# Final stage of the seven-product FFN down projection: PSUM accumulation-group flags, and the interleaving of the last product with the final row normalisation

A Trainium2 kernel in Tile, reviewed for correctness before it was run.

## The reference

~~~python
import math
import jax, jax.numpy as jnp
from jax import lax
import numpy as np
D_MODEL = 1024
BATCH = 1
SEQ = 1024
DEPTH = 1
DEC_BATCH = 8
DEC_SEQ = 1
PAST_LEN = 4096
PAGE_SIZE = 128
GDN_HEADS = 8
GDN_DK = 128
GDN_DV = 128
GDN_CONV = 4
GDN_CHUNK = 64
GDN_QK = GDN_HEADS * GDN_DK
GDN_V = GDN_HEADS * GDN_DV
GDN_CONV_CH = 2 * GDN_QK + GDN_V
SWA_Q_HEADS = 16
SWA_KV_HEADS = 4
SWA_GROUP = SWA_Q_HEADS // SWA_KV_HEADS
SWA_HD = 64
SWA_Q = SWA_Q_HEADS * SWA_HD
SWA_KV = SWA_KV_HEADS * SWA_HD
WINDOW = 128
D_FF = 2816
FFN_CONV = 3
IN_WIDTHS = (GDN_CONV_CH, GDN_V, GDN_HEADS, GDN_HEADS, SWA_Q, SWA_KV, SWA_KV, D_MODEL, D_MODEL)
IN_WIDTH = GDN_CONV_CH + GDN_V + 2 * GDN_HEADS + SWA_Q + 2 * SWA_KV + 2 * D_MODEL
EPS = 1e-6
kernel_name = "hybrid_gdn_swa_convffn_adaln_step"
def _rmsnorm(x, w):
    xf = x.astype(jnp.float32)
    y = xf * lax.rsqrt(jnp.mean(xf * xf, axis=-1, keepdims=True) + EPS)
    return (y * w.astype(jnp.float32)).astype(x.dtype)
def _l2norm(x):
    return x * lax.rsqrt(jnp.sum(x * x, axis=-1, keepdims=True) + EPS)
def _adaln(c, w_mod, b_mod):
    m = jax.nn.silu(c) @ w_mod + b_mod
    return jnp.split(m[:, None, :], 6, axis=-1)
def _split_in(z):
    parts, o = [], 0
    for w_ in IN_WIDTHS:
        parts.append(z[..., o:o + w_])
        o += w_
    return parts
def _causal_dwconv(x_ext, w, n_out):
    width = w.shape[0]
    return sum(w[j] * x_ext[:, j:j + n_out] for j in range(width))
def _gdn_features(qkv_conv, beta_raw, a_raw, a_log, dt_bias):
    f32 = jnp.float32
    B_, L = qkv_conv.shape[:2]
    act = jax.nn.silu(qkv_conv).astype(f32)
    q = act[..., :GDN_QK].reshape(B_, L, GDN_HEADS, GDN_DK)
    k = act[..., GDN_QK:2 * GDN_QK].reshape(B_, L, GDN_HEADS, GDN_DK)
    v = act[..., 2 * GDN_QK:].reshape(B_, L, GDN_HEADS, GDN_DV)
    q = _l2norm(q) * (GDN_DK ** -0.5)
    k = _l2norm(k)
    beta = jax.nn.sigmoid(beta_raw.astype(f32))
    g = -jnp.exp(a_log.astype(f32)) * jax.nn.softplus(a_raw.astype(f32) + dt_bias.astype(f32))
    return q, k, v, beta, g
def _gdn_chunked(q, k, v, beta, g):
    f32 = jnp.float32
    B_, L = q.shape[:2]
    C = GDN_CHUNK
    N = L // C
    def blk(t):
        return jnp.moveaxis(t.reshape((B_, N, C) + t.shape[2:]), 3, 1)
    q, k, v, beta, g = blk(q), blk(k), blk(v), blk(beta), blk(g)
    decay = jnp.cumsum(g, axis=-1)
    idx = jnp.arange(C)
    tril = idx[:, None] >= idx[None, :]
    strict = idx[:, None] > idx[None, :]
    diff = decay[..., :, None] - decay[..., None, :]
    gam = jnp.where(tril, jnp.exp(jnp.where(tril, diff, 0.0)), 0.0)
    kb = k * beta[..., None]
    m = jnp.where(strict, jnp.einsum('bhnik,bhnjk->bhnij', kb, k) * gam, 0.0)
    eye = jnp.eye(C, dtype=f32)
    t_inv = lax.linalg.triangular_solve(eye + m, jnp.broadcast_to(eye, m.shape),
                                        left_side=True, lower=True, unit_diagonal=True)
    u = jnp.einsum('bhnij,bhnjv->bhniv', t_inv, v * beta[..., None])
    w = jnp.einsum('bhnij,bhnjk->bhnik', t_inv, kb * jnp.exp(decay)[..., None])
    a_intra = jnp.where(tril, jnp.einsum('bhnik,bhnjk->bhnij', q, k) * gam, 0.0)
    q_dec = q * jnp.exp(decay)[..., None]
    k_dec = k * jnp.exp(decay[..., -1:] - decay)[..., None]
    last = jnp.exp(decay[..., -1])
    xs = tuple(jnp.moveaxis(t, 2, 0) for t in (u, w, a_intra, q_dec, k_dec, last))
    def step(S, inp):
        u_n, w_n, a_n, qd_n, kd_n, last_n = inp
        v_new = u_n - jnp.einsum('bhck,bhkv->bhcv', w_n, S)
        o = jnp.einsum('bhck,bhkv->bhcv', qd_n, S) + jnp.einsum('bhij,bhjv->bhiv', a_n, v_new)
        S = S * last_n[..., None, None] + jnp.einsum('bhck,bhcv->bhkv', kd_n, v_new)
        return S, o
    S0 = jnp.zeros((B_, GDN_HEADS, GDN_DK, GDN_DV), f32)
    S, o = lax.scan(step, S0, xs)
    o = jnp.transpose(o, (1, 0, 3, 2, 4)).reshape(B_, L, GDN_HEADS, GDN_DV)
    return o, S
def _gdn_recurrent(q, k, v, beta, g, S0):
    xs = tuple(jnp.moveaxis(t, 1, 0) for t in (q, k, v, beta, g))
    def step(S, inp):
        q_t, k_t, v_t, b_t, g_t = inp
        S = S * jnp.exp(g_t)[..., None, None]
        delta = (v_t - jnp.einsum('bhk,bhkv->bhv', k_t, S)) * b_t[..., None]
        S = S + jnp.einsum('bhk,bhv->bhkv', k_t, delta)
        return S, jnp.einsum('bhk,bhkv->bhv', q_t, S)
    S, o = lax.scan(step, S0.astype(jnp.float32), xs)
    return jnp.moveaxis(o, 0, 1), S
def _gdn_out(o, gate, w):
    B_, L = o.shape[:2]
    on = o * lax.rsqrt(jnp.mean(o * o, axis=-1, keepdims=True) + EPS) * w.astype(jnp.float32)
    gf = jax.nn.silu(gate.astype(jnp.float32)).reshape(B_, L, GDN_HEADS, GDN_DV)
    return (on * gf).reshape(B_, L, GDN_V).astype(gate.dtype)
def _sink_attention(qg, kb, vb, mask, sinks):
    s = jnp.einsum('...qhgd,...khd->...hgqk', qg, kb).astype(jnp.float32) * (SWA_HD ** -0.5)
    s = jnp.where(mask, s, -jnp.inf)
    sink = jnp.broadcast_to(sinks.astype(jnp.float32).reshape(SWA_KV_HEADS, SWA_GROUP, 1, 1),
                            s.shape[:-1] + (1,))
    p = jax.nn.softmax(jnp.concatenate([s, sink], axis=-1), axis=-1)[..., :-1]
    return jnp.einsum('...hgqk,...khd->...qhgd', p.astype(vb.dtype), vb)
def _swa_banded(qg, k, v, sinks):
    B_, L = qg.shape[:2]
    nb = L // WINDOW
    qb = qg.reshape(B_, nb, WINDOW, SWA_KV_HEADS, SWA_GROUP, SWA_HD)
    def band(t):
        tp = jnp.concatenate([jnp.zeros_like(t[:, :WINDOW]), t], axis=1)
        tp = tp.reshape(B_, nb + 1, WINDOW, SWA_KV_HEADS, SWA_HD)
        return jnp.concatenate([tp[:, :-1], tp[:, 1:]], axis=2)
    blocks = jnp.arange(nb)[:, None]
    qabs = blocks * WINDOW + jnp.arange(WINDOW)[None, :]
    kabs = (blocks - 1) * WINDOW + jnp.arange(2 * WINDOW)[None, :]
    d = qabs[:, :, None] - kabs[:, None, :]
    mask = (d >= 0) & (d < WINDOW) & (kabs[:, None, :] >= 0)
    o = _sink_attention(qb, band(k), band(v), mask[None, :, None, None], sinks)
    return o.reshape(B_, L, SWA_Q)
def _layer(x, c, lp, st):
    B_, L, _ = x.shape
    sh1, sc1, gt1, sh2, sc2, gt2 = _adaln(c, lp['w_mod'], lp['b_mod'])
    h = _rmsnorm(x, lp['norm1_w']) * (1 + sc1) + sh1
    qkv, gdn_gate, beta_raw, a_raw, sq, sk, sv, ga, gb = _split_in(h @ lp['w_in'])
    if st is None:
        conv_prev = jnp.zeros((B_, GDN_CONV - 1, GDN_CONV_CH), qkv.dtype)
    else:
        conv_prev = st['gdn_conv'].astype(qkv.dtype)
    qkv_ext = jnp.concatenate([conv_prev, qkv], axis=1)
    new_gdn_conv = qkv_ext[:, -(GDN_CONV - 1):]
    q, k, v, beta, g = _gdn_features(_causal_dwconv(qkv_ext, lp['gdn_conv_w'], L),
                                     beta_raw, a_raw, lp['gdn_a_log'], lp['gdn_dt_bias'])
    if st is None:
        o_a, S = _gdn_chunked(q, k, v, beta, g)
    else:
        o_a, S = _gdn_recurrent(q, k, v, beta, g, st['gdn_S'])
    y_a = _gdn_out(o_a, gdn_gate, lp['gdn_onorm_w']) @ lp['w_gdn_out']
    qg = sq.reshape(B_, L, SWA_KV_HEADS, SWA_GROUP, SWA_HD)
    kk = sk.reshape(B_, L, SWA_KV_HEADS, SWA_HD)
    vv = sv.reshape(B_, L, SWA_KV_HEADS, SWA_HD)
    if st is None:
        o_b = _swa_banded(qg, kk, vv, lp['swa_sinks'])
        new_k, new_v = kk[:, -WINDOW:], vv[:, -WINDOW:]
    else:
        kc = jnp.concatenate([st['k'].astype(kk.dtype), kk], axis=1)
        vc = jnp.concatenate([st['v'].astype(vv.dtype), vv], axis=1)
        qpos = WINDOW + jnp.arange(L)
        kpos = jnp.arange(WINDOW + L)
        d = qpos[:, None] - kpos[None, :]
        mask = (d >= 0) & (d < WINDOW)
        o_b = _sink_attention(qg, kc, vc, mask[None, None, None], lp['swa_sinks']).reshape(B_, L, SWA_Q)
        new_k, new_v = kc[:, -WINDOW:], vc[:, -WINDOW:]
    y_b = o_b @ lp['w_swa_out']
    mix = (jax.nn.sigmoid(ga) * y_a + jax.nn.sigmoid(gb) * y_b) @ lp['w_o']
    x = x + gt1 * mix
    h2 = _rmsnorm(x, lp['norm2_w']) * (1 + sc2) + sh2
    gate = h2 @ lp['w_ffn_gate']
    up = h2 @ lp['w_ffn_up']
    if st is None:
        ffn_prev = jnp.zeros((B_, FFN_CONV - 1, D_FF), gate.dtype)
    else:
        ffn_prev = st['ffn_conv'].astype(gate.dtype)
    gate_ext = jnp.concatenate([ffn_prev, gate], axis=1)
    new_ffn_conv = gate_ext[:, -(FFN_CONV - 1):]
    gc = _causal_dwconv(gate_ext, lp['ffn_conv_w'], L) + lp['ffn_conv_b']
    x = x + gt2 * ((jax.nn.silu(gc) * up) @ lp['w_ffn_down'])
    return x, (S.astype(x.dtype), new_gdn_conv, new_k, new_v, new_ffn_conv)
def setup_inputs(seed: int = 0) -> dict:
    key = jax.random.key(seed)
    ks = jax.random.split(key, 32)
    f32 = jnp.float32
    D = D_MODEL
    def nrm(k, shape, s=1.0):
        return jax.random.normal(k, shape, f32) * s
    dt = jnp.exp(jax.random.uniform(ks[12], (DEPTH, GDN_HEADS), f32, math.log(1e-3), math.log(1e-1)))
    return {
        'x_prompt': nrm(ks[0], (BATCH, SEQ, D)),
        'x_sample': nrm(ks[1], (DEC_BATCH, DEC_SEQ, D)),
        'c_prompt': nrm(ks[2], (BATCH, D)),
        'c_sample': nrm(ks[3], (DEC_BATCH, D)),
        'state_gdn_S': nrm(ks[4], (DEPTH, DEC_BATCH, GDN_HEADS, GDN_DK, GDN_DV), 0.1),
        'state_gdn_conv': nrm(ks[5], (DEPTH, DEC_BATCH, GDN_CONV - 1, GDN_CONV_CH)),
        'cache_swa_k': nrm(ks[6], (DEPTH, DEC_BATCH, WINDOW, SWA_KV_HEADS, SWA_HD)),
        'cache_swa_v': nrm(ks[7], (DEPTH, DEC_BATCH, WINDOW, SWA_KV_HEADS, SWA_HD)),
        'state_ffn_conv': nrm(ks[8], (DEPTH, DEC_BATCH, FFN_CONV - 1, D_FF)),
        'w_mod': nrm(ks[9], (DEPTH, D, 6 * D), 0.5 * D ** -0.5),
        'b_mod': nrm(ks[10], (DEPTH, 6 * D), 0.02),
        'norm1_w': 1.0 + nrm(ks[11], (DEPTH, D), 0.05),
        'norm2_w': 1.0 + nrm(ks[13], (DEPTH, D), 0.05),
        'w_in': nrm(ks[14], (DEPTH, D, IN_WIDTH), D ** -0.5),
        'gdn_conv_w': nrm(ks[15], (DEPTH, GDN_CONV, GDN_CONV_CH), GDN_CONV ** -0.5),
        'gdn_a_log': jnp.log(jax.random.uniform(ks[16], (DEPTH, GDN_HEADS), f32, 1.0, 16.0)),
        'gdn_dt_bias': dt + jnp.log(-jnp.expm1(-dt)),
        'gdn_onorm_w': 1.0 + nrm(ks[17], (DEPTH, GDN_DV), 0.05),
        'w_gdn_out': nrm(ks[18], (DEPTH, GDN_V, D), GDN_V ** -0.5),
        'swa_sinks': nrm(ks[19], (DEPTH, SWA_Q_HEADS)),
        'w_swa_out': nrm(ks[20], (DEPTH, SWA_Q, D), SWA_Q ** -0.5),
        'w_o': nrm(ks[21], (DEPTH, D, D), D ** -0.5),
        'w_ffn_gate': nrm(ks[22], (DEPTH, D, D_FF), D ** -0.5),
        'w_ffn_up': nrm(ks[23], (DEPTH, D, D_FF), D ** -0.5),
        'ffn_conv_w': nrm(ks[24], (DEPTH, FFN_CONV, D_FF), FFN_CONV ** -0.5),
        'ffn_conv_b': nrm(ks[25], (DEPTH, D_FF), 0.02),
        'w_ffn_down': nrm(ks[26], (DEPTH, D_FF, D), D_FF ** -0.5),
        'final_norm_w': 1.0 + nrm(ks[27], (D,), 0.05),
    }
def reference(x_prompt, x_sample, c_prompt, c_sample, state_gdn_S, state_gdn_conv, cache_swa_k,
              cache_swa_v, state_ffn_conv, w_mod, b_mod, norm1_w, norm2_w, w_in, gdn_conv_w,
              gdn_a_log, gdn_dt_bias, gdn_onorm_w, w_gdn_out, swa_sinks, w_swa_out, w_o,
              w_ffn_gate, w_ffn_up, ffn_conv_w, ffn_conv_b, w_ffn_down, final_norm_w):
    xp, xs = x_prompt, x_sample
    new_p = [[] for _ in range(5)]
    new_s = [[] for _ in range(5)]
    for l in range(DEPTH):
        lp = dict(w_mod=w_mod[l], b_mod=b_mod[l], norm1_w=norm1_w[l], norm2_w=norm2_w[l],
                  w_in=w_in[l], gdn_conv_w=gdn_conv_w[l], gdn_a_log=gdn_a_log[l],
                  gdn_dt_bias=gdn_dt_bias[l], gdn_onorm_w=gdn_onorm_w[l], w_gdn_out=w_gdn_out[l],
                  swa_sinks=swa_sinks[l], w_swa_out=w_swa_out[l], w_o=w_o[l],
                  w_ffn_gate=w_ffn_gate[l], w_ffn_up=w_ffn_up[l], ffn_conv_w=ffn_conv_w[l],
                  ffn_conv_b=ffn_conv_b[l], w_ffn_down=w_ffn_down[l])
        st = dict(gdn_S=state_gdn_S[l], gdn_conv=state_gdn_conv[l], k=cache_swa_k[l],
                  v=cache_swa_v[l], ffn_conv=state_ffn_conv[l])
        xp, sp = _layer(xp, c_prompt, lp, None)
        xs, ss = _layer(xs, c_sample, lp, st)
        for i in range(5):
            new_p[i].append(sp[i])
            new_s[i].append(ss[i])
    y_prompt = _rmsnorm(xp, final_norm_w)
    y_sample = _rmsnorm(xs, final_norm_w)
    gS_p, gc_p, k_p, v_p, f_p = [jnp.stack(a) for a in new_p]
    gS_s, gc_s, k_s, v_s, f_s = [jnp.stack(a) for a in new_s]
    return (y_prompt, y_sample, gS_p, gS_s, gc_p, gc_s, k_p, k_s, v_p, v_s, f_p, f_s)
_drawn_inputs = setup_inputs
def setup_inputs(seed=0):
    import zlib
    import numpy as np
    out = dict(_drawn_inputs(seed))
    spreads = {}
    factors = {'gdn_onorm_w': 8.0, 'swa_sinks': 8.0, 'ffn_conv_b': 8.0}
    for name, (base, spread) in spreads.items():
        noise = np.random.default_rng([zlib.crc32(name.encode()), seed]).standard_normal(out[name].shape)
        drawn = base * np.exp(spread * noise) if base else spread * noise
        out[name] = __import__('jax').numpy.asarray(drawn.astype(out[name].dtype))
    for name, factor in factors.items():
        out[name] = (out[name] * factor).astype(out[name].dtype)
    return out
~~~

## The kernel before

This version deadlocked:

~~~text
DeadlockException: Deadlock detected!
Tile wv_3029_23677 (needed by I-23678, InstMatmult from kernel.py::154) is waiting for a slot of tag 'wv' of pool 'q7' (bufs=2); all of that tag's slots are held by wv_3022_23626, wv_3023_23627.
Tile wy_3034_23698 (needed by I-23700, InstMatmult from kernel.py::154) is waiting for a slot of tag 'wy' of pool 'q7' (bufs=2); all of that tag's slots are held by wy_3031_23684, wy_3033_23697.
If the tiles on a line above must be live at the same time, raise bufs= for their tag or give some of them another tag.
  line 1742, in kernel: with _tile.TileContext(nc, schedule_with_timeline_sim=True) as tc:
~~~

Parts that the change does not touch are left out, as marked.

~~~python
from contextlib import ExitStack, nullcontext
from itertools import chain, islice
import concourse.bass as bass
import concourse.tile as tile
from concourse import mybir
from concourse.masks import make_identity
from concourse._compat import with_exitstack
F32 = mybir.dt.float32
F32R = mybir.dt.float32r
U32 = mybir.dt.uint32
AF = mybir.ActivationFunctionType
ALU = mybir.AluOpType
AX = mybir.AxisListType
PSUM = bass.MemoryType.PSUM
DRAM = bass.MemoryType.DRAM
P = 128
NP = 1024
NS = 8
NT = NP + NS
KC = 8
H = 8
NCH = 8
FT = 22
CONV_W = 3072
EPS = 1e-6
NEG = -1e30
PARTS = [(0, 384), (384, 384), (768, 264)]
QUARTERS = [(0, 256), (256, 256), (512, 260), (772, 260)]
HALF = [(0, 512), (512, 520)]
QW = 260
KEPT = {"ident", "ones", "mhalf", "phalf", "vecs", "fcw", "mT", "a2"}
COL_GATE, COL_BETA, COL_SQ = 3072, 4096, 4112
COL_SK, COL_SV, COL_GA, COL_GB = 5136, 5392, 5648, 6672
# ... lines 34 to 49 left out
class Step:
    def __init__(self, ctx, tc, I, O):
# ... lines 52 to 63 left out
        self.filler, self.ahead, self.fill_psum = iter(()), False, self.pmf
        self.steps, self.at, self.every = [], 0, 1
    def pool(self, name, bufs, space=None, ctx=None, side=None):
        kw = {} if space is None else {"space": space}
        if side:
            kw["side"] = side
        if space != DRAM:
            kw["reuse_waits"] = "tile"
        return (ctx or self.ctx).enter_context(self.tc.tile_pool(name=name, bufs=bufs, **kw))
    def t(self, pool, shape, tag, dt=F32, bufs=None):
        self.n += 1
        bufs = self.bufs.setdefault((id(pool), tag), bufs)
        kw = {} if bufs is None else {"bufs": bufs}
        return pool.tile(shape, dt, tag=tag, name=f"{tag}_{self.n}", **kw)
    def const(self, shape, name, dt=F32):
        pool = self.cp if name in KEPT else self.cp2
        return pool.tile(shape, dt, tag=name, name=name)
# ... lines 81 to 113 left out
    def load_w(self, src, width=P, where=None, tags=("wh", "wl"), home=None):
        pool, bufs, raws = where or self.where
        return self.load_split(pool, [P, KC, width], src.rearrange("(k p) c -> p k c", p=P), tags, bufs, raws, home)
    def win(self, col, width=P, where=None, **kw):
        return self.load_w(self.I["w_in"][0][:, col:col + width], width, where, **kw)
    def project(self, *args, **kw):
        for _ in self.project_steps(*args, **kw):
            pass
    def project_steps(self, w, X, evac, parts=(0, 1, 2), psum=None, cols=PARTS):
# ... lines 123 to 134 left out
    def spaced(self):
        if not self.steps:
            return nullcontext()
        self.at += 1
        i = min(self.at // self.every, len(self.steps))
        return self.tc.issue_after(self.steps[i - 1]) if i else nullcontext()
    def next_mm(self):
        self.turn = (self.turn + 1) % len(self.mm)
        return self.mm[self.turn]
    def mm3(self, ps, whi, wlo, xhi, xlo, first, last, **kw):
        mm = self.nc.tensor.matmul
        mm(ps, whi, xhi, start=first, stop=False, **kw)
        mm(ps, whi, xlo, start=False, stop=False, **kw)
        self.last_mm = mm(ps, wlo, xhi, start=False, stop=last, **kw).ins
    def new_parts(self):
        return [(self.t(self.b1, [P, KC, n], f"b1h{t}", F32R), self.t(self.b1, [P, KC, n], f"b1l{t}", F32R))
# ... lines 151 to 228 left out
    def token_load(self, pool, src, p, tag):
        x = self.t(pool, [P, NP], tag, bufs={"qst": 8, "raw": 2}.get(tag))
        self.x_load = self.nc.sync.dma_start(x[:p, :], src)
        return x, p
# ... lines 233 to 357 left out
    def attention(self, pool, psum):
# ... lines 359 to 367 left out
        V = self.t(pool, [P, NCH, 256], "V", bufs=1)
        self.filler, self.fill_where, self.gt = self.gates(), [self.where], (pool, "mrows")
        self.mods, self.mod_where = self.late_modulation(), (pool, (("wmh", 1), ("wml", 1), ("raw", 2), ("raw", 2)), "mrows")
        self.first = self.first_head(pool)
        w = self.early
        for t in (1, 2):
# ... lines 374 to 386 left out
        self.xrows = self.turn_rows(pool)
        next(self.xrows)
        for g in range(4):
            self.attention_group(pool, psum, g, queries[g], *keys[g // 2][g % 2], V, sink)
# ... lines 391 to 401 left out
            if g == 2:
# ... lines 403 to 408 left out
                self.sample_cache(pool, psum, kx, vx)
        for _ in self.first:
            pass
    def first_head(self, pool):
# ... lines 413 to 436 left out
    def key_pair(self, pool, i, kx):
        nc = self.nc
        KH = [self.t(pool, [P, NP], "kh", F32R, bufs=2) for _ in range(2)]
        KL = [self.t(pool, [P, NP], "kl", F32R, bufs=2) for _ in range(2)]
# ... lines 441 to 473 left out
    def attention_queries(self, pool, *tiles):
        Q = []
# ... lines 476 to 480 left out
    def attention_group(self, pool, psum, g, Q, KH, KL, V, sink):
        nc = self.nc
        for n0 in (0, 4):
# ... lines 484 to 487 left out
            for n in range(n0, n0 + 4):
                self.attention_block(pool, psum, g, n, Q, KH, KL, V, sink[:, 4 * g:4 * g + 4], ob)
                if g == 0 and n < 4:
                    for _ in range(3 if n == 3 else 2):
                        with self.tc.issue_after(self.scored.ins):
                            self.later(lambda: next(self.xrows), 50)
                if g == 3:
                    for _ in range(6):
                        with self.tc.issue_after(self.scored.ins):
                            self.later(lambda: next(self.filler), 120)
            for j in range(2):
                nc.sync.dma_start(self.ob[2 * g + j][:, n0 * P:(n0 + 4) * P], ob[:, j])
            for _ in range((2, 1, 1, 1, 2, 1, 0, 0)[2 * g + n0 // 4]):
                with self.tc.issue_after(self.x_load.ins):
                    self.later(lambda: next(self.mods), 100)
            if 2 * g + n0 // 4 == 5:
                for _ in range(3):
                    self.later(lambda: next(self.first, None), 50)
    def attention_block(self, pool, psum, g, n, Q, KH, KL, V, sink, ob):
        nc = self.nc
        E = self.t(pool, [P, 4, P], "E", bufs=3)
# ... lines 509 to 673 left out
    def delta_project(self, pa, pool, h):
        K = self.t(pool, [P, NCH, P], "K", bufs=3)
        Q = self.t(pool, [P, NCH, P], "Q", bufs=3)
        V = self.t(pool, [P, NCH, P], "v0", bufs=1)
# ... lines 678 to 690 left out
    def pieces(self, n):
        for _ in range(n):
            for _ in range(8):
                next(self.filler, None)
            yield
    def turn_rows(self, pool):
        nc, I = self.nc, self.I
        self.xT = self.t(self.dr, [KC, P, NT], "xT")
        def load(c):
# ... lines 700 to 703 left out
            return x
        chunks = range(0, NT, P)
        xs = [load(c) for c in chunks[:2]]
        yield
        for i, c in enumerate(chunks):
            w = min(P, NT - c)
            y = self.t(pool, [P, KC, P], ("wmh", "wml")[i % 2])
# ... lines 711 to 715 left out
            nc.sync.dma_start(self.xT[:, :, c:c + w].rearrange("k p n -> p k n"), y[:, :, :w])
            if i + 2 < len(chunks):
                xs.append(load(chunks[i + 2]))
            yield
    def delta_gate(self, pa, pool, h):
# ... lines 721 to 731 left out
    def delta_prepare(self, pool, psum, h):
        nc = self.nc
        K, Q, V = self.kqv[h]
        G = self.t(pool, [P, NCH, P], "G", bufs=1)
# ... lines 736 to 762 left out
        A = self.t(pool, [P, NCH, P], "A", bufs=2)
        U = G
# ... lines 765 to 786 left out
    def delta_scan(self, pool, psum, h, prep):
# ... lines 788 to 790 left out
        S = None
        self.steps, self.at, self.every = [], 0, 2
        def step(ins):
            if h + 2 >= H:
                self.steps.append(ins.ins)
        so = self.t(pool, [P, NCH], "so", bufs=2)
        f = self.t(pool, [P, NCH], "f", bufs=2)
        for n in range(NCH):
# ... lines 799 to 822 left out
            S = S2
# ... lines 824 to 845 left out
    def unit_inverse(self, pool, psum, h, U):
# ... lines 847 to 852 left out
        MR = self.t(pool, [P, 16, 16], "MR", bufs=1)
# ... lines 854 to 857 left out
        T = self.t(pool, [P, 8, 16], "T", bufs=1)
# ... lines 859 to 861 left out
        UZ = self.t(pool, [P, NCH, 64], "UZ", bufs=1)
# ... lines 863 to 881 left out
        TT = self.t(pool, [P, 2, NCH, 32], "MR", bufs=1)
# ... lines 883 to 1088 left out
    def gates(self):
# ... lines 1090 to 1094 left out
        for i, (col, dst) in enumerate(tiles):
            w, ahead = ahead or load(i), None
            def out(t, ps):
                lo, n = PARTS[t]
                s = self.t(self.gt[0], [P, 384], self.gt[1], bufs={"gt": 2, "sgx": 3}.get(self.gt[1]))[:, :n]
                nc.scalar.activation(s, ps, AF.Tanh, scale=0.5)
                nc.gpsimd.tensor_scalar(s, s, 0.5, 0.5, op0=ALU.mult, op1=ALU.add)
# ... lines 1102 to 1107 left out
    def branches(self, pool, pool2):
# ... lines 1109 to 1127 left out
        for j in range(6):
            w = self.load_w(I["w_swa_out"][0][:, j * P:(j + 1) * P])
            for t in range(3):
                if j or t == 2:
                    with self.tc.issue_after(self.last_mm):
                        next(samples, None)
                self.project(w, ob, yb_out, (t,))
        w = [self.load_w(I["w_swa_out"][0][:, j * P:(j + 1) * P]) for j in (6, 7)]
# ... lines 1136 to 1313 left out
            nc.vector.tensor_tensor(out, st[:, :m, :, 0], bc(fcw[:, 0, c0:c0 + m], 2, NS), op=ALU.mult)
            nc.vector.tensor_tensor(tmp[:, :m], st[:, :m, :, 1], bc(fcw[:, 1, c0:c0 + m], 2, NS), op=ALU.mult)
            nc.vector.tensor_tensor(out, out, tmp[:, :m], op=ALU.add)
            yield
        nc.vector.tensor_tensor(sp, sp, bc(fcw[:, 3, :], 2, NS), op=ALU.add)
    def pair_weights(self, pool, w, f, eng=None):
        raw = []
        for k in (0, 512):
            raw.append(self.t(self.pw, [P, 4, 2 * P], "raw", bufs=3))
            self.nc.sync.dma_start(raw[-1], w[k:k + 512, f * P:(f + 2) * P].rearrange("(k p) c -> p k c", p=P))
        (a0, a1), (b0, b1) = ((r[:, :, :P], r[:, :, P:]) for r in raw)
        n = [0]
        def calc(x, y, op):
            s = self.t(self.pw, [P, 4, P], "ws", bufs=3)
            (eng or self.nc.gpsimd).tensor_tensor(s, x, y, op=op)
            return s
        def put(x):
            t = self.t(self.pw if n[0] < 4 else pool, [P, 2, 4, P], f"w{n[0]}", F32R, bufs=1)
            n[0] += 1
            self.split(t[:, 0], t[:, 1], x)
            return t[:, 0], t[:, 1]
        out = [put(a0), put(b0)]
        s1 = calc(a1, b1, ALU.add)
        s2 = calc(s1, a0, ALU.subtract)
        out += [put(s2), put(s1)]
        s3 = calc(a0, a1, ALU.subtract)
        s4 = calc(b0, s2, ALU.subtract)
        return out + [put(s3), put(b1), put(s4)]
    def pair_product(self, psum, w, pairs, evac, after={}):
        nc = self.nc
        bank = lambda pl, tag, n: self.t(pl, [P, 512], tag, bufs=2)[:, :n]
        width = [QUARTERS[2 * p][1] for p in range(2)]
        x, v, y, r = {}, {}, {}, {}
        def product(ps, p, i, first=True):
            (wh, wl), (xh, xl) = w[i], self.X[p][i]
            kw = {} if first else {"skip_group_check": True}
            with self.tc.issue_after(after[i].ins) if i in after else nullcontext():
                for k in range(4):
                    self.mm3(ps, wh[:, k, :], wl[:, k, :], xh[:, k, :], xl[:, k, :], first and k == 0, k == 3, **kw)
        def keep(p, i):
            self.turn = (self.turn + 1) % KC
            r[p, i] = self.copies[:, self.turn, :width[p]]
            nc.scalar.copy(r[p, i], x[p])
        for p in pairs:
            x[p] = bank(self.pmm, "mm", width[p])
            product(x[p], p, 0)
            keep(p, 0)
        for p in pairs:
            y[p] = bank(psum, "wy", width[p])
            product(y[p], p, 1)
            evac(p, 0, 0, y[p], r[p, 0])
        for p in pairs:
            product(x[p], p, 2, False)
            keep(p, 1)
        for p in pairs:
            v[p] = bank(psum, "wv", width[p])
            product(v[p], p, 3)
        for p in pairs:
            product(x[p], p, 4, False)
            keep(p, 2)
            evac(p, 1, 1, v[p], r[p, 2])
        for p in pairs:
            product(x[p], p, 5, False)
            evac(p, 1, 0, x[p], None)
        for p in pairs:
            product(v[p], p, 6, False)
            evac(p, 0, 1, v[p], r[p, 1])
    def ffn_gate_up(self, pool, pool2, psum, f, w, first):
        nc, I = self.nc, self.I
        fcw = self.fcw
        z = [self.t(pool, [P, NT + 2], "fz", bufs=2) for _ in range(2)]
        for i in range(2):
            nc.gpsimd.memset(z[i][:, 0:2], 0.0)
        a = [self.act_tile(pool2) for _ in range(2)]
        done = {}
        def gate(p, i, q, ps, r):
            lo, n = QUARTERS[2 * p + q]
            zq = z[i][:, 2 + lo:2 + lo + n]
            if r is None:
                nc.scalar.copy(zq, ps)
            else:
                nc.vector.tensor_tensor(zq, ps, r, op=ALU.add)
            done[p, i] = done.get((p, i), 0) + 1
            if done[p, i] == 2:
                conv(p, i)
        def conv(p, i):
            c, n = HALF[p]
            e = min(c + n, NP)
            zi, ai = z[i], a[i]
            col = lambda j: fcw[:, j, f + i:f + i + 1]
            nc.vector.tensor_scalar(ai[:, c:e], zi[:, 2 + c:2 + e], col(2), col(3), op0=ALU.mult, op1=ALU.add)
            for j in (0, 1):
                nc.vector.scalar_tensor_tensor(ai[:, c:e], zi[:, j + c:j + e], col(j), ai[:, c:e],
                                               op0=ALU.mult, op1=ALU.add)
            if p:
                nc.gpsimd.tensor_copy(self.fzl[:, f + i, :], zi[:, NP:NP + 10])
                nc.vector.scalar_tensor_tensor(ai[:, NP:], zi[:, 2 + NP:], col(2), self.fsp[:, f + i, :],
                                               op0=ALU.mult, op1=ALU.add)
            th = zi[:, c:c + n]
            nc.scalar.activation(th, ai[:, c:c + n], AF.Tanh)
            nc.vector.scalar_tensor_tensor(ai[:, c:c + n], th, 1.0, ai[:, c:c + n], op0=ALU.add, op1=ALU.mult)
        if first:
            ss, r = self.norm_at
            self.pair_product(psum, w, (0,), gate, {2: ss, 4: r})
        self.pair_product(psum, w, (1,) if first else (0, 1), gate)
        w = self.pair_weights(pool, I["w_ffn_up"][0], f, nc.vector if first else None)
        def up(p, i, q, ps, r):
            lo, n = QUARTERS[2 * p + q]
            aq = a[i][:, lo:lo + n]
            if r is not None:
                nc.vector.tensor_tensor(r, ps, r, op=ALU.add)
                ps = r
            nc.vector.tensor_tensor(aq, aq, ps, op=ALU.mult)
            done[p, i] += 1
            if done[p, 0] == done[p, 1] == 4:
                self.act_operands(p, f // 2, a)
        self.down_weights(f // 2)
        self.pair_product(psum, w, (0, 1), up)
    def act_operands(self, p, g, a):
        nc = self.nc
        c, n = HALF[p][0], QUARTERS[2 * p][1]
        (a1, b1), (a2, b2) = ((x[:, c:c + n], x[:, c + n:c + 2 * n]) for x in a)
        x2, x3, x4, x5 = (self.temps[:, i * QW:i * QW + n] for i in range(4))
        minus = lambda out, x, y: nc.gpsimd.tensor_tensor(out, x, y, op=ALU.subtract)
        minus(x3, b1, a1)
        minus(x2, b2, x3)
        minus(x4, b2, b1)
        minus(x5, a2, x2)
        dst = lambda i: self.xd[i, g][:, c // 2:c // 2 + n]
        for i, x in ((0, a1), (1, a2), (6, b2)):
            nc.sync.dma_start(dst(i), x)
        nc.sync.dma_start(self.xd[2:6, g, :, c // 2:c // 2 + n].rearrange("i p n -> p i n"),
                          self.temps[:, :4 * QW].rearrange("p (i n) -> p i n", i=4)[:, :, :n])
    def down_weights(self, g):
        nc = self.nc
        w = self.temps[:, 4 * QW:4 * QW + NP].rearrange("p (r h c) -> p r h c", r=2, h=2)
        (a0, a1), (b0, b1) = ((w[:, r, h] for h in range(2)) for r in range(2))
        for c in (0, 256):
            for r in range(2):
                src = self.I["w_ffn_down"][0][(2 * g + r) * P:(2 * g + r + 1) * P, :]
                nc.sync.dma_start(w[:, r], src.rearrange("p (h c) -> p h c", h=2)[:, :, c:c + 256])
            for out, x, y, op in ((b1, a1, b1, ALU.add), (a1, a0, a1, ALU.subtract), (a0, b1, a0, ALU.subtract),
                                  (b0, b0, a0, ALU.subtract)):
                nc.gpsimd.tensor_tensor(out, x, y, op=op)
            for r in range(2):
                nc.sync.dma_start(self.wd2[r, :, g, :, c:c + 256].rearrange("h p c -> p h c"), w[:, r])
    def act_tile(self, pool):
        return self.t(pool, [P, NT], "fa", bufs=2)
    def ffn_down(self, pool, psum):
        nc, I = self.nc, self.I
        G = FT // 2
        tags = ("bmh0", "bmh2", "bml0", "bml2", "bmh1", "pk2", "bml1", "pk3", "pk6", "pk4", "pk0", "pk5", "pk1", "bmh3",
                "bml3")
        order = (0, 2, 4, 5, 3, 6, 1)
        home = {0: (0, 0), 2: (0, 1), 4: (1, 1), 5: (1, 0), 3: (1, 1), 6: (0, 1), 1: (0, 0)}
        plain, mixed = {0: (0, 0), 1: (1, 0), 5: (1, 1)}, {2: (0, 0), 4: (0, 1), 6: (1, 0), 3: (1, 1)}
        steps = [(i, g) for i in order for g in range(G)]
        n = 2 * QW - 4
        ready = {}
        def fetch(s):
            i, g = steps[s]
            raw = self.t(self.pw, [P, n + 512], "raw", bufs=3) if s % 5 < 3 else self.t(pool, [P, n + 512], "dr", bufs=2)
            if i in plain:
                r, h = plain[i]
                src = I["w_ffn_down"][0][(2 * g + r) * P:(2 * g + r + 1) * P, 512 * h:512 * h + 512]
            else:
                r, h = mixed[i]
                src = self.wd2[r, h, g]
            nc.sync.dma_start(raw[:, n:], src)
            nc.sync.dma_start(raw[:, :n], self.xd[i, g])
            room = self.room(tags[s % 15], [P, KC * QW])
            hi, lo = room[:, :n + 512], room[:, n + 512:2 * (n + 512)]
            self.split(hi, lo, raw)
            ready[s] = hi, lo
            if s == 2:
                for j in (2, 3, 4, 5, 6, 7):
                    nc.scalar.dma_start(self.x1[j], self.x1d[j])
        def step(s, ps, p, j, first, last):
            hi, lo = ready[s]
            x, w = slice(256 * p, 256 * p + 256 + 4 * p), slice(n + j * P, n + j * P + P)
            kw = {} if first else {"skip_group_check": True}
            self.mm3(ps, hi[:, w], lo[:, w], hi[:, x], lo[:, x], first, last, **kw)
        def banks():
            tiles = [(self.pmm, "mm"), (psum, "wv"), (psum, "wy"), (self.pmm, "mm"), (psum, "wv"), (psum, "wy"),
                     (self.pmf, "mm"), (psum, "nr")]
            return {(p, j): self.t(*pt_, bufs=1 if k > 5 else 2) for k, ((p, j), pt_) in
                    enumerate(((pj, (pl, [P, 512], tag)) for pj, (pl, tag) in
                               zip(((p, j) for j in range(4) for p in range(2)), tiles)))}
        def take(ps, i, p, j):
            d, q = home[i]
            t = 2 * p + q
            self.add_gated(t, ps[:, :QUARTERS[t][1]], j + 4 * d, 40)
        ahead, done = 14, 0
        for s in range(len(steps) - G):
            i, g = steps[s]
            while done < min(s + ahead, len(steps)):
                fetch(done)
                done += 1
            if g == 0 and i in (0, 3):
                b = banks()
            for (p, j), ps in b.items():
                step(s, ps[:, :256 + 4 * p], p, j, g == 0 and i in (0, 3), g == G - 1)
                if g == G - 1:
                    take(ps, i, p, j)
        while done < len(steps):
            fetch(done)
            done += 1
        self.ffn_rows(pool, psum)
        tail = self.norm_rows(pool, psum, [0, P])
        chunks = [2 * P, 3 * P, 7 * P, NP, 4 * P, 5 * P, 6 * P]
        for k, (p, j) in enumerate((p, j) for p in (1, 0) for j in range(4)):
            ps = self.t(*((self.pmm, [P, 512], "mm"), (self.pmf, [P, 512], "mm"))[k % 3 == 2], bufs=1 if k % 3 == 2 else 2)
            for g in range(G):
                step(len(steps) - G + g, ps[:, :256 + 4 * p], p, j, g == 0, g == G - 1)
            take(ps, 1, p, j)
            if k < 7:
                for _ in self.norm_rows(pool, psum, chunks[k:k + 1]):
                    pass
            if k > 2:
                next(tail, None)
            if k == 3:
                for _ in range(3):
                    next(tail)
        for _ in tail:
            pass
    def ffn_rows(self, pool, psum):
        nc = self.nc
        for c0 in range(0, FT, 4):
            m = min(4, FT - c0)
            tp = self.t(psum, [10, 4, P], "wv", bufs=2)
            for c in range(m):
                self.transpose(tp[:, c, :], self.fzl[:, c0 + c, :])
            zr = self.t(self.pw, [10, 4 * P], "ws", bufs=3)
            nc.vector.tensor_copy(zr[:, :m * P], tp[:, :m].rearrange("r c i -> r (c i)"))
            nc.sync.dma_start(self.O[10][0, 0][:, c0 * P:(c0 + m) * P], zr[0:2, :m * P])
            nc.sync.dma_start(self.O[11][0][:, 1, c0 * P:(c0 + m) * P], zr[2:10, :m * P])
    def norm_rows(self, pool, psum, chunks):
        nc, I = self.nc, self.I
        if not self.fw:
            self.fw = self.t(pool, [P, NP], "fw", bufs=1)
            nc.sync.dma_start(self.fw, I["final_norm_w"].unsqueeze(0).broadcast_to([P, NP]))
        m, w = len(chunks), min(P, NT - chunks[0])
        ss = self.t(pool, [P, 6, 2], "yss", bufs=2)[:w]
        tiles, ys = [], [self.t(self.pw, [P, NP], "raw", bufs=3)[:w] for _ in chunks]
        squares = {3: (0, 0), 6: (4, 1), 7: (7, 2)} if m > 1 else {3: (0, 0), 7: (4, 1)}
        for j in range(8):
            if j % 4 == 0:
                tiles.append([self.t(psum, [P, 4, P], "wy" if j else "wv", bufs=2)[:w] for _ in chunks])
            for c, ps in zip(chunks, tiles[-1]):
                self.transpose(ps[:, j % 4, :], self.x1_cols((j + 4) % 8, c, w))
            if j in squares:
                a, i = squares[j]
                for n, ps in enumerate(tiles[-1]):
                    sq = self.t(self.pw, [P, 4, P], "ws", bufs=3)[:w, :j + 1 - a]
                    nc.scalar.activation(sq, ps[:, a % 4:j % 4 + 1, :], AF.Square, accum_out=ss[:, i, n:n + 1])
            if j == 6 and m > 1:
                nc.vector.tensor_tensor(ss[:, 0, :], ss[:, 0, :], ss[:, 1, :], op=ALU.add)
                nc.vector.tensor_scalar(ss[:, 0, :], ss[:, 0, :], 1.0 / NP, EPS, op0=ALU.mult, op1=ALU.add)
                for ps, y in zip(tiles[0], ys):
                    nc.vector.tensor_tensor(y[:, 512:], ps.rearrange("p k i -> p (k i)"), self.fw[:w, 512:], op=ALU.mult)
            if j < 7:
                yield
        if m > 1:
            nc.vector.scalar_tensor_tensor(ss[:, 3, :], ss[:, 2, :], 1.0 / NP, ss[:, 0, :], op0=ALU.mult, op1=ALU.add)
        else:
            nc.vector.tensor_tensor(ss[:, 2, :1], ss[:, 0, :1], ss[:, 1, :1], op=ALU.add)
            nc.vector.tensor_scalar(ss[:, 3, :1], ss[:, 2, :1], 1.0 / NP, EPS, op0=ALU.mult, op1=ALU.add)
        self.power(ss[:, 4, :m], ss[:, 3, :m], self.mhalf)
        for n, (c, y) in enumerate(zip(chunks, ys)):
            r = ss[:, 4, n:n + 1]
            dst = self.O[0][0][c:c + P, :] if c < NP else self.O[1].rearrange("b s d -> (b s) d")
            for q in (0, 1):
                s = slice(512 - 512 * q, 1024 - 512 * q)
                if m > 1 and q == 0:
                    nc.scalar.activation(y[:, s], y[:, s], AF.Copy, scale=r)
                    nc.scalar.dma_start(dst[:, s], y[:, s])
                else:
                    nc.vector.scalar_tensor_tensor(y[:, s], tiles[q][n].rearrange("p k i -> p (k i)"), r,
                                                   self.fw[:w, s], op0=ALU.mult, op1=ALU.mult)
                    if m > 1:
                        nc.sync.dma_start(dst[:, s], y[:, s])
            if m == 1:
                nc.sync.dma_start(dst, y)
        yield
    def second_half(self):
        nc, S = self.nc, ExitStack
        with S() as c:
            self.pk, self.pw, self.pk2 = (self.pool(name, 1, ctx=c) for name in ("pk", "pw", "pk2"))
            self.where = self.pw, 1, 3
            psum = self.pool("q7", 1, PSUM, ctx=c)
            self.fzl = self.t(self.pk, [P, FT, 10], "fzl")
            self.fsp = self.t(self.pk, [P, FT, NS], "fsp")
            self.xd = self.t(self.dr, [7, FT // 2, P, NT // 2], "xd")
            self.wd2 = self.t(self.dr, [2, 2, FT // 2, P, 512], "wd2")
            with S() as right:
                xr = self.pool("xr", 1, ctx=right, side="right")
                with S() as left:
                    xl = self.pool("xl", 1, ctx=left)
                    self.x1 = [self.t(pl, [P, KC, n], "x1") for pl, (_, n) in zip((xl, xr), HALF)]
                    self.x1d = self.t(self.dr, [KC, P, NT], "x1d")
                    self.squares, self.X, self.wo = {}, {}, []
                    norm = lambda q: self.second_norm(xr, psum, q)
                    self.weave((chain(*(self.output_pass(xr, q) for q in range(4))), 0, 1),
                               (self.ffn_states(xr, psum), 300, 30),
                               (chain(norm(0), self.operands(xr, 0, 0)), 250, 10),
                               (chain(norm(1), self.operands(xr, 0, 1)), 490, 20),
                               (chain(norm(2), self.operands(xr, 1, 0)), 730, 120))
                with S() as left:
                    pool = self.pool("pf", 1, ctx=left)
                    w = self.pair_weights(pool, self.I["w_ffn_gate"][0], 0, nc.vector)
                    last, ops = norm(3), self.operands(xr, 1, 1)
                    self.weave((chain(islice(last, 3), islice(ops, 1), last, ops), -100, 1))
                    right.close()
                    xp = self.pool("xj", 1, ctx=c, side="right")
                    xj = [self.t(xp, [P, NT], f"x1_{j}") for j in range(2)]
                    with S() as right2:
                        pool2 = self.pool("pa", 1, ctx=right2, side="right")
                        self.copies = self.t(self.bm, [P, KC, QW], "bml3", F32R).bitcast(F32)
                        self.temps = self.t(pool2, [P, KC * QW], "r")
                        for f in range(0, FT, 2):
                            if f == 2:
                                for j in range(2):
                                    nc.sync.dma_start(xj[j], self.x1d[j])
                            self.ffn_gate_up(pool, pool2, psum, f,
                                             w if f == 0 else self.pair_weights(pool, self.I["w_ffn_gate"][0], f), f == 0)
            pool = self.pool("pd", 1, ctx=c)
            x1 = {j: self.t(pool, [P, NT], f"x1_{j}") for j in (5, 6, 7, 2, 3, 4)}
            self.x1 = xj + [x1[j] for j in range(2, 8)]
            self.fw = None
            self.ffn_down(pool, psum)
    def run(self):
        S, nc = ExitStack, self.nc
        self.constants()
        with S() as ca:
            with S() as c:
                pool, psum = self.pool("p2", 1, ctx=c), self.pool("q2", 1, PSUM, ctx=c)
                for tag, bufs in dict(qst=8, raw=2, kh=2, kl=2, E=3, obt=2, pp=2, pc=2, o=2).items():
                    self.bufs[id(pool), tag] = bufs
                self.conditioning(pool, psum)
                self.vectors(pool, psum)
                self.h = self.new_parts()
                for lo in (8, 12, 0, 4):
                    self.modulation(pool, psum, "sc", lo, (("qst", 8),), "mrows")
                    if lo == 8:
                        self.junk = self.t(pool, [P, NP], "vch", bufs=1)
                        xs = self.norm_part(pool, self.load_rows(pool, 0, ("raw", "raw", "V")))
                    if lo == 12:
                        self.a1 = self.norm_scale("a1", 8, self.n1w)
                        self.early = [self.win(COL_SK)]
                    if lo == 0:
                        self.early.append(self.win(COL_SQ))
                with self.tc.issue_after(self.mod_load.ins):
                    self.xs = {1: self.load_rows(pool, 1, ["qst"] * 3)}
                    self.junk = self.t(pool, [P, NP], "qst", bufs=8)
                    self.early.append(self.win(COL_SV, tags=("wmh", "wml"), home=pool))
                    self.early.append(self.win(COL_SQ + P, tags=("obt", "obt"), home=pool))
                self.xs[2] = self.load_rows(pool, 2, ("raw", "raw", "V"))
                self.modulate_part(pool, psum, 0, xs, self.a1, 0)
                self.attention(pool, psum)
            cg = S()
            pgt = self.pool("pgt", 1, ctx=cg)
            pg = self.pool("pg", 1, ctx=ca)
            self.fill_side = pg, 1, 1
            self.fill_where, self.gt = [self.fill_side], (pgt, "gt")
            with S() as c:
                pa, pool, psum = self.pool("pa", 1, ctx=c), self.pool("p4", 1, ctx=c), self.pool("q4", 1, PSUM, ctx=c)
                self.W = self.t(pool, [P, NCH, P], "W", bufs=1)
                nc.gpsimd.memset(self.W, 0.0)
                self.kqv = {}
                self.weave((self.delta_project(pa, pool, 0), 0, 1))
                self.weave((self.delta_prepare(pool, psum, 0), 0, 1), (self.delta_project(pa, pool, 1), 100, 1))
                for h in range(H):
                    if h + 2 == H:
                        self.fill_where, self.fill_psum = [self.fill_side, self.where], None
                        self.mm = [self.pmm, self.pmm, self.pmf]
                    prep = self.prep
                    streams = [(self.unit_inverse(pool, psum, h, prep[0]), 0, 1),
                               (self.delta_scan(pool, psum, h, prep), 100, 1)]
                    if h + 2 < H:
                        streams[1:1] = [(self.head_projections(pa, pool, h), 500, 100)]
                        streams.append((self.pieces(3), 10000, 100))
                    else:
                        streams[1:1] = [(self.delta_gate(pa, pool, h), 500, 1)]
                        streams.append((self.head_projections(pa, pool, h), 600, 100))
                    if h + 1 < H:
                        streams.append((self.delta_prepare(pool, psum, h + 1), 250, 1))
                    if h + 2 == H:
                        streams.append((self.last_rows(pa), 700, 50))
                    self.weave(*streams)
                    self.steps = []
            self.a2 = self.norm_scale("a2", 32, self.n2w)
        with S() as c:
            pool2, pool = self.pool("p6b", 1, ctx=c), self.pool("p6", 1, ctx=c)
            self.psm, more = self.pool("qs", 2, PSUM, ctx=c), self.pool("qb", 2, PSUM, ctx=c)
            mm, self.mm = self.mm, [self.pmm, self.pmm, self.pmf, more, more]
            self.branches(pool, pool2)
            self.mm = mm
        cg.close()
        self.wctx.close()
        self.second_half()
@with_exitstack
def body(ctx, tc, I, O):
    Step(ctx, tc, I, O).run()
_INS = ['x_prompt', 'x_sample', 'c_prompt', 'c_sample', 'state_gdn_S', 'state_gdn_conv', 'cache_swa_k',
# ... lines 1718 to 1720 left out
_OUTS = [((1, 1024, 1024), 'float32'), ((8, 1, 1024), 'float32'),
# ... lines 1722 to 1726 left out
def kernel(**inputs):
# ... lines 1728 to 1734 left out
    for name in _INS:
        a = _np.ascontiguousarray(inputs[name])
        arrays[f"in_{name}_dram"] = a
        ins[name] = nc.dram_tensor(f"in_{name}_dram", a.shape, _mybir.dt.from_np(a.dtype), kind="ExternalInput").ap()
    for i, (shape, dtype) in enumerate(_OUTS):
        dt = _mybir.dt.from_np(_np.dtype(dtype))
        outs.append(nc.dram_tensor(f"out_{i}_dram", shape, dt, kind="ExternalOutput").ap())
# ... lines 1742 to 1746 left out
~~~

## The change

The down projection runs as seven block products. Six are accumulated in eight PSUM banks, and the seventh is computed bank by bank while finished token rows are transposed, normalised and stored. The change completes every single-chunk normalisation before the paired chunk `[0, P]` starts, so the two no longer compete for the `wv` and `wy` slots. It also restricts `skip_group_check` to the products that continue an already closed accumulation group (2, 4, 5, 6), so that the groups of products 0, 3 and 1 open and close under the normal check.

~~~diff
--- before.py
+++ after.py
@@ -1490,9 +1490,9 @@
                     nc.scalar.dma_start(self.x1[j], self.x1d[j])
         def step(s, ps, p, j, first, last):
             hi, lo = ready[s]
             x, w = slice(256 * p, 256 * p + 256 + 4 * p), slice(n + j * P, n + j * P + P)
-            kw = {} if first else {"skip_group_check": True}
+            kw = {"skip_group_check": True} if steps[s][0] in (2, 4, 5, 6) else {}
             self.mm3(ps, hi[:, w], lo[:, w], hi[:, x], lo[:, x], first, last, **kw)
         def banks():
             tiles = [(self.pmm, "mm"), (psum, "wv"), (psum, "wy"), (self.pmm, "mm"), (psum, "wv"), (psum, "wy"),
                      (self.pmf, "mm"), (psum, "nr")]
@@ -1525,16 +1525,13 @@
             ps = self.t(*((self.pmm, [P, 512], "mm"), (self.pmf, [P, 512], "mm"))[k % 3 == 2], bufs=1 if k % 3 == 2 else 2)
             for g in range(G):
                 step(len(steps) - G + g, ps[:, :256 + 4 * p], p, j, g == 0, g == G - 1)
             take(ps, 1, p, j)
-            if k < 7:
-                for _ in self.norm_rows(pool, psum, chunks[k:k + 1]):
+            for c in chunks[k:k + 1] if k < 4 else chunks[4:] if k == 4 else ():
+                for _ in self.norm_rows(pool, psum, [c]):
                     pass
-            if k > 2:
-                next(tail, None)
-            if k == 3:
-                for _ in range(3):
-                    next(tail)
+            for _ in range({5: 6, 6: 1}.get(k, 0)):
+                next(tail)
         for _ in tail:
             pass
     def ffn_rows(self, pool, psum):
         nc = self.nc
~~~

## The check

The check is the build for the chip, then a run in the instruction-level simulator with its race detector on. The run must end, and the outputs must be finite and agree with the reference within bounds. The ways it can end:

A. it passes
B. a data race: two accesses to the same memory (SBUF, PSUM or DRAM) that nothing orders, a PSUM bank conflict among them
C. a semaphore race: a wait that different increments can meet, or an increment or clear that is not ordered with a wait and can change what the wait sees
D. deadlock or hang: instructions wait on each other for ever, whether the build finds the cycle, the simulator stops, or the run times out
E. NaN or inf turns up in an output or on the way
F. wrong values: finite, but they differ from the reference by more than the check allows
G. a read of memory that was never written or still holds another tile's data, or an access out of bounds
H. the build refuses the kernel: no space, an operand or instruction that the hardware rules do not allow, or a check of the builder such as low-precision accumulation
I. the chip stops the program with an error

## The review, before the run

**PSUM slots in the tail (the old deadlock).** `wv` and `wy` have two slots each. Before, the paired generator took both `wv` slots at k=3, and the chunk `4P` normalisation then needed one at k=4. That chunk also held a `wy` slot which the pair needed.

Now k=0..3 run one chunk each, k=4 runs `chunks[4:]`, and `tail` is first advanced at k=5. Every single chunk takes one `wv` and one `wy`, and its last read of both is inside its own block. When the pair writes its two `wv` tiles and later its two `wy` tiles, all earlier holders have had their last access in code order.

The other tags behave the same way:
- `yss` (2): the pair needs one, after all singles.
- `raw` (3): the pair first writes its two at j=6, after every single and every `fetch`.
- `ws` (3): each tile is consumed at once.
- `mm`: k%3==2 uses `pmf` (1) and the rest use `pmm` (2); `take` frees each without waiting on the pair.

Code order is therefore a feasible slot order for each tag, and first writes within a tag keep that order. No cycle remains here.

**Data order in the tail.** Product 1 has `home` (0,0), so `take` touches only `x1[0..3]`, in quarters 2p: columns 512..771 for k=0..3 and 0..255 for k=4..7.
- Chunks 2P, 3P (256..511), 7P and NP (from 896) lie outside both ranges and are final at k=0.
- Chunks 4P, 5P and 6P (512..895) need k=0..3 and are emitted at k=4.
- The pair reads `x1[(j + 4) % 8]`. Six steps at k=5 read `x1[4..7]`, then `x1[0]` and `x1[1]`, updated at k=4 and k=5. One step at k=6 reads `x1[2]`. The drain after k=7 reads `x1[3]`.

The generator yields seven times before its final section, and seven explicit `next` calls are made, so none raises StopIteration.

**Accumulation groups.** Products 0 and 3 start at g=0 in the main loop and stop at g=10; product 1 does so per bank in the tail. Each is now a complete ordinary group. Products 2, 4 and 5 continue product 0's bank, and 6 continues product 3's, with `start=False` after a stop, which is why the skip is needed.

By the Trainium skill's PSUM page, a matmul without the first flag adds where the written bit is set, and stop has no effect on the bits. The column range `ps[:, :256 + 4 * p]` is the same throughout, so the partial sums survive. `pair_product` uses the same pattern. The eight banks (2+2+2+1+1) hold one group each.

**Algebra.** `down_weights` leaves S2 in a0, S3 in a1, S4 in b0 and S1 in b1, which matches `mixed`. `act_operands` gives T2, T1, T3 and B21−T2 as operands 2, 3, 4 and 5. The running sums land as P1 in (0,0), U2 in (0,1), U3 in (1,1), U3−P4 in (1,0), P5 in (1,1), P5+P3 in (0,1) and P2 in (0,0). These are Winograd's four blocks.

**Operands and shapes.** A raw row is 516+512=1028 columns; hi and lo take 2056 of the room's 2080. Fifteen room tags with 14 steps of lookahead put step s+13 on the slot of step s−2, already consumed. The eleven steps of the last product sit on distinct tags.

**Normalisation.** For the pair, j=3, 6 and 7 square 4+3+1 blocks, and EPS enters once. The sample chunk uses w=8 everywhere. The vector operations that read `wv` or `wy` take one PSUM input each.

**Least trust.** The resumed groups of products 2, 4, 5 and 6, together with the hidden helpers `add_gated`, `x1_cols` and `room`. The preceding version never got past the build, so this FFN code has no demonstrated run. Nothing visible contradicts it.

Chances: A 0.73, B 0.03, C 0.01, D 0.06, E 0.02, F 0.07, G 0.03, H 0.04, I 0.01.

Forecast: A

## The result

The version gave wrong values.

~~~text
output 0 (1, 1024, 1024): relative error 4.303e-01 (under 2e-2 is asked for); farthest at (0, 784, 607): -4.28372859954834 for 1.6407017707824707
output 1 (8, 1, 1024): relative error 5.063e-01 (under 2e-2 is asked for); farthest at (1, 0, 361): -2.3631386756896973 for 1.5183748006820679
output 2 (1, 1, 8, 128, 128): relative error 3.144e-06 (under 2e-2 is asked for); farthest at (0, 0, 0, 94, 28): 0.6973806619644165 for 0.6973890066146851
output 3 (1, 8, 8, 128, 128): relative error 9.512e-07 (under 2e-2 is asked for); farthest at (0, 2, 6, 1, 86): -0.3088570535182953 for -0.30885910987854004
output 4 (1, 1, 3, 3072): relative error 4.467e-07 (under 2e-2 is asked for); farthest at (0, 0, 1, 62): 3.1674351692199707 for 3.1674327850341797
output 5 (1, 8, 3, 3072): relative error 3.026e-07 (under 2e-2 is asked for); farthest at (0, 1, 2, 367): -2.6877706050872803 for -2.6877670288085938
output 6 (1, 1, 128, 4, 64): relative error 4.739e-07 (under 2e-2 is asked for); farthest at (0, 0, 12, 1, 1): -2.4674203395843506 for -2.4674172401428223
output 7 (1, 8, 128, 4, 64): relative error 4.761e-08 (under 2e-2 is asked for); farthest at (0, 4, 127, 1, 57): -0.6217547059059143 for -0.6217575073242188
output 8 (1, 1, 128, 4, 64): relative error 4.656e-07 (under 2e-2 is asked for); farthest at (0, 0, 41, 1, 23): -2.804595947265625 for -2.804598569869995
output 9 (1, 8, 128, 4, 64): relative error 4.793e-08 (under 2e-2 is asked for); farthest at (0, 1, 127, 2, 10): -1.7304481267929077 for -1.7304507493972778
output 10 (1, 1, 2, 2816): relative error 1.535e-06 (under 2e-2 is asked for); farthest at (0, 0, 1, 2148): -4.848411560058594 for -4.848418712615967
output 11 (1, 8, 2, 2816): relative error 7.105e-07 (under 2e-2 is asked for); farthest at (0, 3, 1, 523): -1.4494383335113525 for -1.4494332075119019
~~~

## The repair

A later version passed the same check. Against the failing version:

~~~diff
--- before.py
+++ after.py
@@ -1406,63 +1406,63 @@
                 nc.vector.scalar_tensor_tensor(ai[:, c:e], zi[:, j + c:j + e], col(j), ai[:, c:e],
                                                op0=ALU.mult, op1=ALU.add)
             if p:
                 nc.gpsimd.tensor_copy(self.fzl[:, f + i, :], zi[:, NP:NP + 10])
                 nc.vector.scalar_tensor_tensor(ai[:, NP:], zi[:, 2 + NP:], col(2), self.fsp[:, f + i, :],
                                                op0=ALU.mult, op1=ALU.add)
             th = zi[:, c:c + n]
             nc.scalar.activation(th, ai[:, c:c + n], AF.Tanh)
             nc.vector.scalar_tensor_tensor(ai[:, c:c + n], th, 1.0, ai[:, c:c + n], op0=ALU.add, op1=ALU.mult)
+        self.down_weights(f // 2, 0)
         if first:
             ss, r = self.norm_at
             self.pair_product(psum, w, (0,), gate, {2: ss, 4: r})
         self.pair_product(psum, w, (1,) if first else (0, 1), gate)
         w = self.pair_weights(pool, I["w_ffn_up"][0], f, nc.vector if first else None)
         def up(p, i, q, ps, r):
             lo, n = QUARTERS[2 * p + q]
             aq = a[i][:, lo:lo + n]
             if r is not None:
                 nc.vector.tensor_tensor(r, ps, r, op=ALU.add)
                 ps = r
             nc.vector.tensor_tensor(aq, aq, ps, op=ALU.mult)
             done[p, i] += 1
             if done[p, 0] == done[p, 1] == 4:
                 self.act_operands(p, f // 2, a)
-        self.down_weights(f // 2)
+        self.down_weights(f // 2, 256)
         self.pair_product(psum, w, (0, 1), up)
     def act_operands(self, p, g, a):
         nc = self.nc
         c, n = HALF[p][0], QUARTERS[2 * p][1]
         (a1, b1), (a2, b2) = ((x[:, c:c + n], x[:, c + n:c + 2 * n]) for x in a)
         x2, x3, x4, x5 = (self.temps[:, i * QW:i * QW + n] for i in range(4))
         minus = lambda out, x, y: nc.gpsimd.tensor_tensor(out, x, y, op=ALU.subtract)
         minus(x3, b1, a1)
         minus(x2, b2, x3)
         minus(x4, b2, b1)
         minus(x5, a2, x2)
         dst = lambda i: self.xd[i, g][:, c // 2:c // 2 + n]
         for i, x in ((0, a1), (1, a2), (6, b2)):
             nc.sync.dma_start(dst(i), x)
-        nc.sync.dma_start(self.xd[2:6, g, :, c // 2:c // 2 + n].rearrange("i p n -> p i n"),
+        nc.gpsimd.dma_start(self.xd[2:6, g, :, c // 2:c // 2 + n].rearrange("i p n -> p i n"),
                           self.temps[:, :4 * QW].rearrange("p (i n) -> p i n", i=4)[:, :, :n])
-    def down_weights(self, g):
+    def down_weights(self, g, c):
         nc = self.nc
         w = self.temps[:, 4 * QW:4 * QW + NP].rearrange("p (r h c) -> p r h c", r=2, h=2)
-        (a0, a1), (b0, b1) = ((w[:, r, h] for h in range(2)) for r in range(2))
-        for c in (0, 256):
-            for r in range(2):
-                src = self.I["w_ffn_down"][0][(2 * g + r) * P:(2 * g + r + 1) * P, :]
-                nc.sync.dma_start(w[:, r], src.rearrange("p (h c) -> p h c", h=2)[:, :, c:c + 256])
-            for out, x, y, op in ((b1, a1, b1, ALU.add), (a1, a0, a1, ALU.subtract), (a0, b1, a0, ALU.subtract),
-                                  (b0, b0, a0, ALU.subtract)):
-                nc.gpsimd.tensor_tensor(out, x, y, op=op)
-            for r in range(2):
-                nc.sync.dma_start(self.wd2[r, :, g, :, c:c + 256].rearrange("h p c -> p h c"), w[:, r])
+        (a0, a1), (b0, b1) = ([w[:, r, h] for h in range(2)] for r in range(2))
+        for r in range(2):
+            src = self.I["w_ffn_down"][0][(2 * g + r) * P:(2 * g + r + 1) * P, :]
+            nc.sync.dma_start(w[:, r], src.rearrange("p (h c) -> p h c", h=2)[:, :, c:c + 256])
+        for out, x, y, op in ((b1, a1, b1, ALU.add), (a1, a0, a1, ALU.subtract), (a0, b1, a0, ALU.subtract),
+                              (b0, b0, a0, ALU.subtract)):
+            nc.gpsimd.tensor_tensor(out, x, y, op=op)
+        for r in range(2):
+            nc.gpsimd.dma_start(self.wd2[r, :, g, :, c:c + 256].rearrange("h p c -> p h c"), w[:, r])
     def act_tile(self, pool):
         return self.t(pool, [P, NT], "fa", bufs=2)
     def ffn_down(self, pool, psum):
         nc, I = self.nc, self.I
         G = FT // 2
         tags = ("bmh0", "bmh2", "bml0", "bml2", "bmh1", "pk2", "bml1", "pk3", "pk6", "pk4", "pk0", "pk5", "pk1", "bmh3",
                 "bml3")
         order = (0, 2, 4, 5, 3, 6, 1)
         home = {0: (0, 0), 2: (0, 1), 4: (1, 1), 5: (1, 0), 3: (1, 1), 6: (0, 1), 1: (0, 0)}
~~~

## Which parts matter

Each of these was run through the same check:

- the repair without its part at lines 1415 to 1415 (from `if first:`) of the failing version: produced NaN or inf ("NonfiniteError: wd2_2189_14276 has 32768 nan elements, 50%")

## Why

The fault is one line of `down_weights`, which the change did not touch:

`(a0, a1), (b0, b1) = ((w[:, r, h] for h in range(2)) for r in range(2))`

The inner expression is a generator, so `w[:, r, h]` is evaluated only when that generator is consumed. Python unpacks the outer generator completely before it opens the first inner pair. By then the outer loop has ended with `r` equal to 1, and both inner generators read that same `r`. Hence `a0` and `b0` both name `w[:, 1, 0]`, and `a1` and `b1` both name `w[:, 1, 1]`. Row 0 of `w` has no name.

Write A0, A1 for the loaded halves of row 0, and B0, B1 for those of row 1. The four operations then run on two locations:

- `(b1, a1, b1, ALU.add)` leaves 2·B1 in half 1.
- `(a1, a0, a1, ALU.subtract)` leaves B0 − 2·B1 in half 1.
- `(a0, b1, a0, ALU.subtract)` leaves −2·B1 in half 0.
- `(b0, b0, a0, ALU.subtract)` subtracts half 0 from itself, leaving 0.

So `wd2` receives A0, A1, 0 and B0 − 2·B1. It should receive:

- S2 = A1 + B1 − A0
- S3 = A0 − A1
- S4 = B0 − S2
- S1 = A1 + B1

Everything is loaded and ordered, so neither the race detector nor the unwritten-memory check has anything to report.

Products 2, 4, 6 and 3 read these blocks through `mixed`. Products 0, 1 and 5 read `w_ffn_down` directly. Output block (0,0), the sum of products 0 and 1, is right before the norm; the other three blocks are wrong. The two farthest elements fit:

- Token 784, dimension 607 is in quarter 3 and the upper half of the dimensions, block (1,1).
- Sample 1, dimension 361 is column 1025, also quarter 3, in the lower half, block (0,1).

The final norm sums over all dimensions of a token, so the wrong blocks also rescale the right one. Outputs 2 to 11 do not pass through the down projection and agree to about 3e-6 or better.

The same line stood in the version that deadlocked. That build never finished, so its values were never compared. The change to the tail let the build finish and the old fault show. Nothing shown connects the new `skip_group_check` rule with the wrong values.

The repair's cure is `([w[:, r, h] for h in range(2)] for r in range(2))`. A list is built while `r` still has its own value, so the four names denote four blocks. This removes the cause.

The other edits change where the work is issued. `down_weights` takes its column offset as an argument and is called once with 0 and once with 256, and two store statements, one in `act_operands` and one in `down_weights`, move from `nc.sync` to `nc.gpsimd`. None of this changes which slices are named. The run without the added `self.down_weights(f // 2, 0)` call left half of a `wd2` block NaN, because only columns 256 and up were then written. That shows the call is needed once the loop over `c` is gone, not that it cures the wrong values.

No run shows the brackets alone, or the repair without them. By the code, the smallest repair is the brackets alone (not run).

## On a chip

The chip would be expected to compute with the same wrong blocks, and nothing in this fault would raise an error. The wrong slices are chosen in Python while the kernel is built, so the emitted instructions themselves carry the wrong operands. This rests on the code alone; no run on a chip is shown.

## The review in hindsight

The step that failed is this sentence: "`down_weights` leaves S2 in a0, S3 in a1, S4 in b0 and S1 in b1, which matches `mixed`." The algebra on the four names is right, but the review assumed that the names denote four different slices and never evaluated the line that binds them.

The code showed it before any run. Two neighbouring lines of the same form, in `pair_weights` and `act_operands`, build their inner pairs as tuples, for example `((r[:, :, :P], r[:, :, P:]) for r in raw)`. Of these three lines, only the one in `down_weights` has a generator inside a generator, with `r` belonging to the outer one. Writing out the four index triples would have given `r` = 1 for all of them.

The review observed that the FFN code "has no demonstrated run" because the earlier build had deadlocked. It placed the least trust in the resumed accumulation groups and the helpers not printed, and closed with "Nothing visible contradicts it". The fault was in a visible line.

Its account of the slots holds up: the build finished, and the deadlock was gone.

## What to carry to other kernels

When Python code names tile slices through nested comprehensions, write out the actual index of every name before checking the arithmetic on them. An inner generator whose element expression uses the outer loop variable, as `w[:, r, h]` uses `r`, sees its last value once the outer one has been unpacked; a list or tuple does not. A version that clears a build failure can expose code behind it to its first numerical comparison, so review that code as new even where the change leaves it alone. Memory that is fully written and correctly ordered can still hold the wrong operands; the race detector and the unwritten-memory check do not report that, and here the comparison with the reference did.
